# A change to a kernel

A Trainium2 kernel in raw Bass. Each change is traced through the code before it is run; then its result is given, and at the end why.

## The inputs

From the reference program:

~~~python
D_MODEL = 1024
BATCH = 1
SEQ = 256
DEPTH = 2
N_BRANCH = 4
MIX_W = 256
SGU_GROUPS = 4
SGU_CHUNK = 128
N_Q_HEADS = 4
N_KV_HEADS = 2
HEAD_DIM = 64
WINDOW = 128
ROT_DIM = HEAD_DIM // 4
ROPE_THETA = 500000.0
SHORT_CONV = 3
CONFORMER_CONV = 31
N_GROUPS = 4
EXPERTS_PER_GROUP = 4
N_EXPERTS = N_GROUPS * EXPERTS_PER_GROUP
TOP_K = 2
D_EXPERT = 256
EPS = 1e-6
IN_WIDTHS = (MIX_W, MIX_W,
             N_Q_HEADS * HEAD_DIM, N_KV_HEADS * HEAD_DIM, N_KV_HEADS * HEAD_DIM,
             MIX_W, MIX_W, MIX_W,
             MIX_W, MIX_W)
D_IN = sum(IN_WIDTHS)
kernel_name = 'hybrid_gated_branches_hier_moe'
_drawn_inputs = setup_inputs
def setup_inputs(seed: int = 0) -> dict:
    key = jax.random.key(seed)
    ks = jax.random.split(key, 32)
    L = DEPTH
    f32 = jnp.float32
    def nrm(k, shape, scale):
        return jax.random.normal(k, shape, dtype=f32) * scale
    def gain(k, shape):
        return 1.0 + nrm(k, shape, 0.02)
    return {
        'x': nrm(ks[0], (BATCH, SEQ, D_MODEL), 1.0),
        'positions': jnp.broadcast_to(jnp.arange(SEQ, dtype=jnp.int32)[None], (BATCH, SEQ)),
        'norm1_g': gain(ks[1], (L, D_MODEL)),
        'w_in': nrm(ks[2], (L, D_MODEL, D_IN), D_MODEL ** -0.5),
        'sgu_ln_g': gain(ks[3], (L, MIX_W)),
        'sgu_ln_b': nrm(ks[4], (L, MIX_W), 0.02),
        'sgu_w': nrm(ks[5], (L, SGU_GROUPS, SGU_CHUNK, SGU_CHUNK), SGU_CHUNK ** -0.5),
        'sgu_b': gain(ks[6], (L, SGU_GROUPS, SGU_CHUNK)),
        'q_norm_g': gain(ks[7], (L, HEAD_DIM)),
        'k_norm_g': gain(ks[8], (L, HEAD_DIM)),
        'sinks': nrm(ks[9], (L, N_Q_HEADS), 0.5),
        'conv3_w': nrm(ks[10], (L, SHORT_CONV, MIX_W), SHORT_CONV ** -0.5),
        'conv31_w': nrm(ks[11], (L, CONFORMER_CONV, MIX_W), CONFORMER_CONV ** -0.5),
        'conv31_b': nrm(ks[12], (L, MIX_W), 0.02),
        'cnorm_g': gain(ks[13], (L, MIX_W)),
        'cnorm_b': nrm(ks[14], (L, MIX_W), 0.02),
        'w_branch': nrm(ks[15], (L, N_BRANCH, MIX_W, D_MODEL), MIX_W ** -0.5),
        'w_gate': nrm(ks[16], (L, D_MODEL, N_BRANCH * D_MODEL), D_MODEL ** -0.5),
        'b_gate': nrm(ks[17], (L, N_BRANCH * D_MODEL), 0.02),
        'w_o': nrm(ks[18], (L, D_MODEL, D_MODEL), D_MODEL ** -0.5),
        'norm2_g': gain(ks[19], (L, D_MODEL)),
        'w_group': nrm(ks[20], (L, D_MODEL, N_GROUPS), D_MODEL ** -0.5),
        'b_group': nrm(ks[21], (L, N_GROUPS), 0.01),
        'w_expert': nrm(ks[22], (L, D_MODEL, N_EXPERTS), D_MODEL ** -0.5),
        'b_expert': nrm(ks[23], (L, N_EXPERTS), 0.01),
        'w_e_gate': nrm(ks[24], (L, N_EXPERTS, D_MODEL, D_EXPERT), D_MODEL ** -0.5),
        'w_e_up': nrm(ks[25], (L, N_EXPERTS, D_MODEL, D_EXPERT), D_MODEL ** -0.5),
        'w_e_down': nrm(ks[26], (L, N_EXPERTS, D_EXPERT, D_MODEL), D_EXPERT ** -0.5),
    }
def setup_inputs(seed=0):
    import zlib
    import numpy as np
    out = dict(_drawn_inputs(seed))
    spreads = {}
    factors = {'sgu_ln_g': 20.708,
     'sgu_ln_b': 13.836,
     'q_norm_g': 4.017,
     'k_norm_g': 6.623,
     'sinks': 69.518,
     'cnorm_g': 12.097,
     'cnorm_b': 12.986,
     'b_gate': 3.25,
     'b_group': 90.123,
     'b_expert': 20.924,
     'sgu_b': 5.951,
     'norm2_g': 3.518}
    for name, (base, spread) in spreads.items():
        noise = np.random.default_rng([zlib.crc32(name.encode()), seed]).standard_normal(out[name].shape)
        drawn = base * np.exp(spread * noise) if base else spread * noise
        out[name] = __import__('jax').numpy.asarray(drawn.astype(out[name].dtype))
    for name, factor in factors.items():
        out[name] = (out[name] * factor).astype(out[name].dtype)
    return out
~~~

## The kernel

This version passes the check below. Parts that the changes do not touch are left out, as marked.

~~~python
from contextlib import ExitStack
import numpy as np
import concourse.bass as bass
from concourse import mybir
F32 = mybir.dt.float32
F32R = mybir.dt.float32r
I32 = mybir.dt.int32
ALU = mybir.AluOpType
ACT = mybir.ActivationFunctionType
AX = mybir.AxisListType.X
P = 128
EPS = 1e-6
ROPE_THETA = 500000.0
NEG = -1.0e30
RAW = 4
PART = 4
UNIT = 2048
DMAS = 2
def trunk(nc, x_in, positions, norm1_g, w_in, sgu_ln_g, sgu_ln_b, sgu_w, sgu_b, q_norm_g, k_norm_g, sinks,
          conv3_w, conv31_w, conv31_b, cnorm_g, cnorm_b, w_branch, w_gate, b_gate, w_o,
          norm2_g, w_group, b_group, w_expert, b_expert, w_e_gate, w_e_up, w_e_down, out):
    DEPTH, D, D_IN = w_in.shape
    SEQ = x_in.shape[1]
    T = SEQ // P
    KT = D // P
    NBR, MIX = w_branch.shape[1], w_branch.shape[2]
    CT = MIX // P
    GS = sgu_w.shape[1]
    HD = q_norm_g.shape[1]
    NQ = sinks.shape[1]
    NKV = (D_IN - 7 * MIX - NQ * HD) // (2 * HD)
    NH = NQ + NKV
    ROT = HD // 4
    HALF = ROT // 2
    K3, K31 = conv3_w.shape[1], conv31_w.shape[1]
    NG = w_group.shape[2]
    NE = w_expert.shape[2]
    EPG = NE // NG
    F = w_e_gate.shape[3]
    FT = F // P
    NR = NG + NE
# ... lines 42 to 48 left out
    NA, NM = len(units_a), len(units_m)
    assert all(n % r == 0 for n in (NA, NM) for r in (RAW, PART))
    G0, Y0, O0 = 10, 26, 30
    AHEAD = PART - 1
    def width(n, moe):
        kind, _, h = ("gu", 0, 0) if moe else units_a[n]
        return UNIT // 2 if kind == "in_last" or (kind == "out" and h == 1) else UNIT
    class At:
        def __init__(self, l, passes, moe):
            self.l, self.passes, self.moe = l, passes, moe
        def unit(self, n):
            return (self.l + 1) * NA + self.passes * NM + n if self.moe else self.l * NA + self.passes * NM + n
        def ring(self, n):
            return self.unit(n) + 1
        def slot(self, n, ring):
            return n % ring
        def landed(self, n):
            layers = self.l + 1 if self.moe else self.l
            return 16 * DMAS * (layers * (NA // RAW) + self.passes * (NM // RAW) + n // RAW + 1)
    with ExitStack() as ctx:
        def sb(name, shape, dt=F32):
            return ctx.enter_context(nc.sbuf_tensor(name, shape, dt))
        def sem(name):
            return ctx.enter_context(nc.semaphore(name))
# ... lines 73 to 101 left out
        NROW = K31 + 3 + K3
# ... lines 103 to 134 left out
        def take(n):
            at_small[0] += n
            return small[:, at_small[0] - n:at_small[0]]
        r1 = take(24 * T).rearrange("p (i t) -> p i t", t=T)
        r4 = take(12 * T * NG).rearrange("p (i t g) -> p i t g", t=T, g=NG)
        lg = take(T * NR).rearrange("p (t r) -> p t r", t=T)
        cmf = take(T * 8).rearrange("p (t m) -> p t m", t=T)
        cwf = take(NG * 16).rearrange("p (g m) -> p g m", g=NG)
        cwt = take(2 * NG * EPG).rearrange("p (q e) -> p q e", e=EPG)
        cnt = take(4 * NG).rearrange("p (i g) -> p i g", g=NG)
        pr = take(T * NE).rearrange("p (t g e) -> p t g e", t=T, g=NG)
        cmr = sb("cmr", [P, T, 16], F32R)
        tab_f = sb("tab_f", [P, 3, 8])
        tab = sb("tab", [P, 3, 8], I32)
# ... lines 149 to 180 left out
        def merged_part(h, q):
            return h[:, 4 * (q % 2):4 * (q % 2) + 4, P * (q // 2):P * (q // 2) + P]
        bank = [ctx.enter_context(nc.psum_tensor(f"bank{i}", [P, 512], F32)) for i in range(8)]
        landed = [sem(f"landed{i}") for i in range(RAW)]
        hi_done = sem("hi_done")
        split_done = sem("split_done")
# ... lines 187 to 194 left out
        def S(name):
            if name not in names:
                names[name] = sem(name)
            return names[name]
        DVE_STEPS = 157
        class Steps:
            def __init__(self, eng, s):
                self.eng, self.s, self.n = eng, s, 0
                self.base = 0
            def at(self, base):
                self.base, self.n = base, 0
            def do(self, ins):
                ins.then_inc(self.s, 1)
                self.n += 1
                self.eng.wait_ge(self.s, self.base + self.n)
            def mark(self, ins):
                ins.then_inc(self.s, 1)
                self.n += 1
                return self.n
            def upto(self, n):
                self.eng.wait_ge(self.s, self.base + n)
        block = ctx.enter_context(nc.Block())
        @block.sync
        def _(sp):
# ... lines 219 to 222 left out
            def norm_gains(l):
                sp.dma_start(g1[:, :], norm1_g[l].rearrange("(p c) -> p c", c=KT)).then_inc(par_g, 16)
# ... lines 225 to 240 left out
            def row(w, l):
                return w[l].unsqueeze(0).to_broadcast([P, w.shape[1]])
            def router_parameters(l):
                sp.dma_start(wr[:, :, 0:NG], w_group[l].rearrange("(p c) e -> p c e", c=KT)).then_inc(par_r, 16)
                sp.dma_start(wr[:, :, NG:NR], w_expert[l].rearrange("(p c) e -> p c e", c=KT)).then_inc(par_r, 16)
                sp.dma_start(rb[0:NG, :], b_group[l].unsqueeze(1)).then_inc(par_r, 16)
                sp.dma_start(rb[NG:NR, :], b_expert[l].unsqueeze(1)).then_inc(par_r, 16)
                sp.dma_start(g2[:, :], norm2_g[l].rearrange("(p c) -> p c", c=KT)).then_inc(par_r, 16)
# ... lines 249 to 285 left out
            def first_units(at, l):
                for n in range(AHEAD):
                    load(at, n, *units_a[n], l)
# ... lines 289 to 293 left out
            with sp.Fori(0, DEPTH) as l:
                before = sp.value_load(tab[0:1, 0, 7:8], min_val=0, max_val=DEPTH * (NG + 1))
                at = At(l, before, False)
                for n in range(AHEAD, NA):
                    load(at, n, *units_a[n], l)
                with sp.Fori(0, NG - 1) as g:
                    at = At(l, before + g, True)
                    for n, (kind, i, h) in enumerate(units_m):
                        load(at, n, kind, i, h, l, g * EPG + i, table=n == NM - 1)
                npass = sp.value_load(tab[0:1, 0, 6:7], min_val=NG, max_val=NG + 1)
                with sp.Fori(NG - 1, npass) as p:
                    g = sp.value_load(tab[0:1, 0, bass.ds(p, 1)], min_val=0, max_val=NG - 1)
                    at = At(l, before + p, True)
                    for n, (kind, i, h) in enumerate(units_m):
                        load(at, n, kind, i, h, l, g * EPG + i)
                nxt = (l + 1) % DEPTH
                first_units(At(l + 1, before + npass, False), nxt)
                sp.wait_ge(S("x_mid"), 4 * (l + 1))
                norm_gains(nxt)
                mixer_parameters(nxt)
                sp.wait_ge(S("gp_hi"), 2 * (before + l) + 2)
                router_parameters(nxt)
            for t in range(T):
# ... lines 317 to 325 left out
            def step(ins):
                ins.then_inc(pool_consts, 1)
                k[0] += 1
                pool.wait_ge(pool_consts, k[0])
# ... lines 330 to 367 left out
            def power(ready, dst, src, width, done, l):
                pool.wait_ge(S(ready), l + 1)
                g.tensor_tensor(dst, src, mhalf[:, 0:width], ALU.pow).then_inc(S(done), 1)
# ... lines 371 to 386 left out
        def _(act):
            a = nc.scalar
            def hi(at, n):
                slot = at.slot(n, RAW)
                act.wait_ge(landed[slot], at.landed(n))
                act.wait_ge(unit_used, at.ring(n))
                w = width(n, at.moe)
                a.activation(w_hi[:, at.slot(n, PART), 0:w], raw[:, slot, 0:w], ACT.Copy).then_inc(hi_done, 1)
            def used(at, n):
                act.wait_ge(unit_used, at.unit(n) + PART + 1)
            def pass_tokens(half, slot):
                a.activation(g_hi[:, 4 * half:4 * half + 4, :], xg[:, 4 * half:4 * half + 4, bass.ds(slot, P)],
                             ACT.Copy).then_inc(S("gp_hi"), 1)
            def scale_rows(l, n, t):
                act.wait_ge(S(n + "_rs"), l + 1)
                a.activation(xn[:, t, :, :], x[:, t, :].rearrange("q (p c) -> q c p", c=KT), ACT.Identity,
                             scale=rstd[:, t:t + 1]).then_inc(S(n + "_xa"), 1)
            act.wait_ge(S("angles"), 1)
            a.activation(cos_sin[:, :, :, :], rope[:, 0, 0:2, 0:2, :], ACT.Sin).then_inc(S("rope_ready"), 1)
            def square(t):
                a.activation(xn[:, t, :, :].rearrange("p k s -> p (k s)"), x[:, t, :], ACT.Square,
                             accum_out=ssq[:, t:t + 1]).then_inc(S("n1_ssq"), 1)
# ... lines 409 to 416 left out
            with act.Fori(0, DEPTH) as l:
                before = act.value_load(tab[0:1, 0, 7:8], min_val=0, max_val=DEPTH * (NG + 1))
                at = At(l, before, False)
                act.wait_ge(par_g, 16 * (l + 1))
                for k in range(KT):
# ... lines 422 to 424 left out
                act.wait_ge(par_a, 16 * 14 * (l + 1))
                a.activation(bg_hi[:, :], bg_raw[:, :], ACT.Copy).then_inc(S("bg_hi_done"), 1)
                for n in range(AHEAD, 6):
                    hi(at, n)
# ... lines 429 to 437 left out
                for t in range(T):
                    a.activation(qkv[:, t, :], bank[2 + t][:, :], ACT.Copy).then_inc(S("win_act"), 1)
                hi(at, 8)
                hi(at, 9)
                hi(at, 10)
                used(at, 5)
                a.activation(c_b[:, :, :].rearrange("p c s -> p (c s)"), bank[0][:, :], ACT.Copy).then_inc(S("win_act"), 1)
                a.activation(c_gate[:, :, :].rearrange("p c s -> p (c s)"), bank[1][:, :],
                             ACT.Copy).then_inc(S("win_act"), 1)
                hi(at, 11)
                hi(at, 12)
# ... lines 449 to 452 left out
                def gate(b):
                    used(at, G0 + 2 * b + 1)
                    for t in range(T):
                        if b == 6 and t == 0:
                            act.wait_ge(S("o_done"), l + 1)
                        a.activation(gates[:, b, t, :], bank[(2 * b + t + 1) % 4][:, :],
                                     ACT.Sigmoid).then_inc(S("gates_done"), 1)
                hi(at, 14)
                for t in range(T):
                    act.wait_ge(S("qk_tp"), T * l + t + 1)
                    a.activation(qk_t[:, t, :], bank[6 + t][:, 0:384], ACT.Copy).then_inc(S("qk_t_done"), 1)
                hi(at, 15)
                gate(0)
# ... lines 466 to 481 left out
                for i, b in enumerate((7, 4, 5)):
                    act.wait_ge(S("p_tp"), 3 * l + i + 1)
                    a.activation(p_t[:, 4 * i:4 * i + 4, :].rearrange("p a s -> p (a s)"), bank[b][:, :],
                                 ACT.Copy).then_inc(S("p_t_done"), 1)
                hi(at, 22)
                act.wait_ge(S("ya_done"), l + 1)
                a.activation(y_hi[:, 0, :], u_t[:, :], ACT.Copy).then_inc(S("y_hi_done"), 1)
                act.wait_ge(S("yc_done"), l + 1)
                a.activation(y_hi[:, 2, :], yc_out, ACT.Copy).then_inc(S("y_hi_done"), 1)
                hi(at, 23)
                gate(4)
                act.wait_ge(S("o_done"), l + 1)
                a.activation(y_hi[:, 1, :], bank[6][:, :], ACT.Copy).then_inc(S("y_hi_done"), 1)
                hi(at, 24)
                hi(at, 25)
                gate(5)
                hi(at, 26)
                act.wait_ge(S("dc_done"), l + 1)
                a.activation(d_sig[:, :, :].rearrange("p c s -> p (c s)"), d_acc[:, :, :].rearrange("p c s -> p (c s)"),
                             ACT.Square).then_inc(S("dsq_done"), 1)
                hi(at, 27)
                gate(6)
                hi(at, 28)
                gate(7)
                hi(at, 29)
                act.wait_ge(S("dv_done"), l + 1)
                a.activation(dn[1], dn[0], ACT.Ln).then_inc(S("dln_done"), 1)
                act.wait_ge(S("dln_done"), l + 1)
                a.activation(dn[1], dn[1], ACT.Exp, scale=-0.5).then_inc(S("dr0_done"), 1)
                act.wait_ge(S("dx_done"), l + 1)
                for c in range(CT):
                    a.activation(d_sig[:, c, :], d_acc[:, c, :], ACT.Silu, bias=cols[:, c, K31 + 2:K31 + 3],
                                 scale=cols[:, c, K31 + 1:K31 + 2]).then_inc(S("yd_done"), 1)
                act.wait_ge(S("yd_done"), CT * (l + 1))
                a.activation(y_hi[:, 3, :], d_sig[:, :, :].rearrange("p c s -> p (c s)"), ACT.Copy).then_inc(S("y_hi_done"), 1)
                for n in range(30, 33):
                    hi(at, n)
                for q in range(4):
                    act.wait_ge(S("m_tp"), 4 * l + q + 1)
                    a.activation(merged_part(h_hi, q), bank[q][:, :].rearrange("p (k s) -> p k s", k=4),
                                 ACT.Copy).then_inc(S("m_hi_done"), 1)
                for n in range(33, NA):
                    hi(at, n)
                at = At(l, before, True)
                hi(at, 0)
                hi(at, 1)
                for t in range(T):
                    act.wait_ge(S("x_mid"), 4 * l + 2 * t + 2)
                    a.activation(xn[:, t, :, :].rearrange("p k s -> p (k s)"), x[:, t, :], ACT.Square,
                                 accum_out=ssq[:, t:t + 1]).then_inc(S("n2_ssq"), 1)
                scale_rows(l, "n2", 0)
                act.wait_ge(par_r, 16 * 5 * (l + 1))
                for k in (0, 1, 4, 5):
                    act.wait_ge(S("n2_t"), 4 * l + k // 2 + 1)
                    a.activation(h32[:, k, :], bank[4 + k // 2][:, 256 * (k % 2):256 * (k % 2) + 256], ACT.Identity,
                                 scale=g2[:, k:k + 1]).then_inc(S("h32_act"), 1)
                for t in range(T):
                    if t == 0:
                        act.wait_ge(S("n2_xa"), l + 1)
                    else:
                        act.wait_ge(S("n2_xd"), l + 1)
                    a.activation(xt_hi[:, t, :, :], xn[:, t, :, :], ACT.Copy).then_inc(S("xt_hi_done"), 1)
                hi(at, 2)
                act.wait_ge(S("gd_done"), l + 1)
                a.activation(r4[:, 2, :, :].rearrange("p t g -> p (t g)"), r4[:, 1, :, :].rearrange("p t g -> p (t g)"),
                             ACT.Exp).then_inc(S("ge_done"), 1)
                for k in range(KT):
                    act.wait_ge(S("g_tp"), KT * l + k + 1)
                    a.activation(xg[:, k, :], bank[4 + k % 4][:, :], ACT.Identity,
                                 scale=g2[:, k:k + 1]).then_inc(S("g_act"), 1)
                    if k == 3:
                        act.wait_ge(S("dm_done"), l + 1)
                        a.activation(r1[:, 8, :], r1[:, 7, :], ACT.Exp).then_inc(S("x2_done"), 1)
                    if k == 5:
                        act.wait_ge(S("g_act"), KT * l + 4)
                        pass_tokens(0, 0)
                act.wait_ge(S("cmf_done"), l + 1)
                a.activation(cmr[:, :, 0:8], cmf[:, :, :], ACT.Copy).then_inc(S("cm_hi_done"), 1)
                act.wait_ge(S("tab_ready"), l + 1)
                act.wait_ge(S("g_act"), KT * (l + 1))
                pass_tokens(1, 0)
                npass = act.value_load(tab[0:1, 0, 6:7], min_val=NG, max_val=NG + 1)
                with act.Fori(0, npass) as p:
                    tile = act.value_load(tab[0:1, 1, bass.ds(p + 1, 1)], min_val=0, max_val=NG - 1)
                    PP = before + p
                    at = At(l, PP, True)
                    def silu(e):
                        act.wait_ge(unit_used, at.unit((1, 3, 6, 9)[e]) + PART + 1)
                        a.activation(sil[:, e % 2, :], bank[6 + e % 2][:, 0:F], ACT.Silu).then_inc(S("sil_done"), 1)
                    def hidden(e):
                        act.wait_ge(S("hid_tp"), EPG * PP + e + 1)
                        a.activation(hd_hi[:, e % 2, :, :].rearrange("p f s -> p (f s)"), bank[6 + e % 2][:, 0:F],
                                     ACT.Copy).then_inc(S("hd_hi_done"), 1)
                    a.activation(warm[:, 0:1], ones[0:1, 0:1], ACT.Silu)
                    hi(at, 3)
                    hi(at, 4)
                    silu(0)
                    hi(at, 5)
                    hidden(0)
                    hi(at, 6)
                    silu(1)
                    hi(at, 7)
                    hi(at, 8)
                    hidden(1)
                    hi(at, 9)
                    silu(2)
                    hi(at, 10)
                    hi(at, 11)
                    hidden(2)
                    silu(3)
                    pass_tokens(0, tile * P)
                    pass_tokens(1, tile * P)
                    ahead = At(l, PP + 1, True)
                    hi(ahead, 0)
                    hidden(3)
                    hi(ahead, 1)
                    for h in range(2):
                        if h == 0:
                            act.wait_ge(S("y_bank"), PP + 1)
                        else:
                            used(at, 11)
                        a.activation(z_hi[:, 512 * h:512 * h + 512], bank[4 + h][:, :], ACT.Copy).then_inc(S("z_hi_done"), 1)
                    hi(ahead, 2)
                for t in range(T):
                    act.wait_ge(S("x_out"), 2 * T * l + 2 * t + 2)
                    square(t)
                scale_rows(l + 1, "n1", 0)
        @block.vector
        def _(dve):
            v = nc.vector
            step = Steps(dve, dve_step)
            def lo(at, n):
                slot, part = at.slot(n, RAW), at.slot(n, PART)
                dve.wait_ge(hi_done, at.unit(n) + 1)
                w = width(n, at.moe)
                v.tensor_tensor(w_lo[:, part, 0:w], raw[:, slot, 0:w], w_hi[:, part, 0:w].bitcast(F32),
                                ALU.subtract).then_inc(split_done, 1)
            def pass_low(passes, half, slot):
                dve.wait_ge(S("gp_hi"), 2 * passes + half + 1)
                k = slice(4 * half, 4 * half + 4)
                v.tensor_tensor(g_lo[:, k, :], xg[:, k, bass.ds(slot, P)], g_hi[:, k, :].bitcast(F32),
                                ALU.subtract).then_inc(S("gp_lo"), 1)
            def bc(ap, shape, axis):
                return ap.unsqueeze(axis).to_broadcast(shape)
            v.memset(dpad[:, :, 0:K31 - 1], 0.0).then_inc(split_done, RAW)
            v.memset(bx[:, 0, 0:K3 - 1], 0.0).then_inc(unit_used, PART)
            v.memset(bx[:, 1, 0:K3 - 1], 0.0)
# ... lines 629 to 656 left out
            def rstd_input(l, n):
                dve.wait_ge(S(n + "_ssq"), T * (l + 1))
                v.tensor_scalar(ssq[:, :], ssq[:, :], 1.0 / D, EPS, ALU.mult, ALU.add).then_inc(S(n + "_ms"), 1)
            def scale_rows(l, n, t):
                dve.wait_ge(S(n + "_rs"), l + 1)
                v.tensor_scalar(xn[:, t, :, :], x[:, t, :].rearrange("q (p c) -> q c p", c=KT), rstd[:, t:t + 1], None,
                                ALU.mult).then_inc(S(n + "_xd"), 1)
# ... lines 664 to 671 left out
            with dve.Fori(0, DEPTH) as l:
                before = dve.value_load(tab[0:1, 0, 7:8], min_val=0, max_val=DEPTH * (NG + 1))
                step.at(n_first + DVE_STEPS * l)
                at = At(l, before, False)
                for k in range(KT):
                    dve.wait_ge(S("h_hi_done"), KT * l + 2 * (k // 2) + 2)
# ... lines 678 to 840 left out
                def conformer_low():
                    dve.wait_ge(S("y_hi_done"), 4 * (l + 1))
                    v.tensor_tensor(y_lo[:, 3, :], d_sig[:, :, :].rearrange("p c s -> p (c s)"),
                                    y_hi[:, 3, :].bitcast(F32), ALU.subtract).then_inc(S("y_lo_done"), 1)
                def merged_low(q):
                    dve.wait_ge(S("m_hi_done"), 4 * l + q + 1)
                    v.tensor_tensor(merged_part(h_lo, q), bank[q][:, :].rearrange("p (k s) -> p k s", k=4),
                                    merged_part(h_hi, q).bitcast(F32), ALU.subtract).then_inc(S("m_lo_done"), 1)
                def merge(n):
                    dve.wait_ge(S("gates_done"), 16 * l + 4 * n + 4)
                    def add(i):
                        t, h = i // 2, i % 2
                        dst = merged[:, t, 512 * h:512 * h + 512]
                        dve.wait_ge(S("y_evac"), 16 * l + 4 * n + i + 1)
                        if n > 1:
                            dve.wait_ge(S("m_add"), 12 * l + 4 * (n - 2) + i + 1)
                        v.tensor_tensor(dst, dst, gates[:, 2 * n + h, t, :], ALU.add).then_inc(S("m_add"), 1)
# ... lines 858 to 883 left out
                for n in range(32, NA):
                    lo(at, n)
                at_m = At(l, before, True)
                lo(at_m, 0)
                for i in range(4):
# ... lines 889 to 901 left out
                    v.tensor_scalar(h32[:, k, :], bank[4 + k // 2][:, 256 * (k % 2):256 * (k % 2) + 256], g2[:, k:k + 1], None,
                                    ALU.mult).then_inc(S("h32_dve"), 1)
                for t in range(T):
                    dve.wait_ge(S("xt_hi_done"), T * l + t + 1)
                    v.tensor_tensor(xt_lo[:, t, :, :], xn[:, t, :, :], xt_hi[:, t, :, :].bitcast(F32),
                                    ALU.subtract).then_inc(S("xt_lo_done"), 1)
                lo(at, 2)
                dve.wait_ge(S("lt_done"), l + 1)
                v.tensor_scalar(lt[:, :], bank[0][0:NR, 0:SEQ], rb[:, 0:1], None, ALU.add).then_inc(S("lt_sb"), 1)
                dve.wait_ge(S("lg_tp"), l + 1)
                step.do(v.tensor_copy(lg[:, :, :], bank[1][:, 0:T * NR].rearrange("p (t r) -> p t r", t=T)))
                gl = lg[:, :, 0:NG]
                el = lg[:, :, NG:NR].rearrange("p t (g e) -> p t g e", g=NG)
                b4 = lambda ap: bc(ap, [P, T, NG], 2)
                wi = lambda i: bc(widx[:, i, :], [P, T, NG], 1)
                def first_max(dst, val, m, i):
                    step.do(v.tensor_reduce(m, val, AX, ALU.max))
                    step.do(v.tensor_tensor(dst, val, b4(m), ALU.is_equal))
                    step.do(v.tensor_tensor(dst, dst, wi(0), ALU.mult))
                    step.do(v.tensor_reduce(r1[:, i, :], dst, AX, ALU.max))
                    step.do(v.tensor_tensor(dst, dst, b4(r1[:, i, :]), ALU.is_equal))
                goh, gm = r4[:, 0], r1[:, 0]
                first_max(goh, gl, gm, 1)
                v.tensor_copy(r4[:, 3], goh).then_inc(S("goh_done"), 1)
                v.tensor_tensor(r4[:, 1], gl, b4(gm), ALU.subtract).then_inc(S("gd_done"), 1)
                for i, w in ((12, 1), (13, 2)):
                    step.do(v.tensor_tensor(r4[:, 8], goh, wi(w), ALU.mult))
                    step.do(v.tensor_reduce(r1[:, i, :], r4[:, 8], AX, ALU.add))
                dve.wait_ge(S("rank_done"), l + 1)
                step.do(v.tensor_tensor(r4[:, 8], bank[2][:, 0:T * NG].rearrange("p (t g) -> p t g", t=T), goh, ALU.mult))
                step.do(v.tensor_reduce(r1[:, 11, :], r4[:, 8], AX, ALU.add))
                step.do(v.tensor_copy(cnt[:, 0, :], bank[2][:, T * NG:T * NG + NG]))
                rk, ov = r1[:, 11, :], r1[:, 14, :]
                step.do(v.tensor_scalar(ov, rk, float(P), None, ALU.is_ge))
                step.do(v.scalar_tensor_tensor(out=r1[:, 15, :], in0=r1[:, 12, :], scalar=float(P), in1=rk,
                                               op0=ALU.mult, op1=ALU.add))
                step.do(v.scalar_tensor_tensor(out=r1[:, 16, :], in0=r1[:, 13, :], scalar=float(P), in1=rk,
                                               op0=ALU.mult, op1=ALU.subtract))
                step.do(v.scalar_tensor_tensor(out=r1[:, 16, :], in0=r1[:, 16, :], scalar=float(2 * P - 1),
                                               in1=r1[:, 15, :], op0=ALU.add, op1=ALU.subtract))
                step.do(v.tensor_tensor(r1[:, 16, :], r1[:, 16, :], ov, ALU.mult))
                pos = r1[:, 17, :]
                step.do(v.tensor_tensor(pos, r1[:, 15, :], r1[:, 16, :], ALU.add))
                for t in range(T):
                    v.tensor_scalar(sel[:, t, :], iota[:, :], r1[:, 17, t:t + 1], None, ALU.is_equal).then_inc(S("sel_done"), 1)
                for t in range(T):
                    v.tensor_scalar(diag[:, t, :], ident[:, :], r1[:, 17, t:t + 1], None, ALU.mult).then_inc(S("diag_done"), 1)
                step.do(v.tensor_tensor(pr, el, bc(goh, [P, T, NG, EPG], 3), ALU.mult))
                ein, oh1, e2, oh2 = r4[:, 4], r4[:, 5], r4[:, 6], r4[:, 7]
                step.do(v.tensor_reduce(ein, pr.rearrange("p t g e -> p t e g"), AX, ALU.add))
                first_max(oh1, ein, r1[:, 3], 4)
                step.do(v.scalar_tensor_tensor(out=e2, in0=oh1, scalar=NEG, in1=ein, op0=ALU.mult, op1=ALU.add))
                first_max(oh2, e2, r1[:, 5], 6)
                v.tensor_tensor(r1[:, 7, :], r1[:, 5, :], r1[:, 3, :], ALU.subtract).then_inc(S("dm_done"), 1)
                dve.wait_ge(S("ge_done"), l + 1)
                step.do(v.tensor_reduce(r1[:, 9, :], r4[:, 2], AX, ALU.add))
                step.do(v.reciprocal(r1[:, 10, :], r1[:, 9, :]))
                step.do(v.tensor_scalar(cnt[:, 1, :], cnt[:, 0, :], float(P), None, ALU.is_gt))
                step.do(v.tensor_tensor(cnt[:, 2, :], cnt[:, 1, :], widx[:, 1, :], ALU.mult))
                step.do(v.tensor_tensor(cnt[:, 3, :], cnt[:, 1, :], widx[:, 2, :], ALU.mult))
                step.do(v.tensor_reduce(tab_f[:, 0, NG:NG + 1], cnt[:, 2, :], AX, ALU.add))
                step.do(v.tensor_reduce(tab_f[:, 1, NG:NG + 1], cnt[:, 3, :], AX, ALU.add))
                step.do(v.tensor_scalar(tab_f[:, 2, NG:NG + 1], tab_f[:, 1, NG:NG + 1], float(NG), None, ALU.add))
                step.do(v.tensor_reduce(tab_f[:, 0, 6:7], cnt[:, 1, :], AX, ALU.add))
                step.do(v.tensor_scalar(tab_f[:, 0, 6:7], tab_f[:, 0, 6:7], float(NG), None, ALU.add))
                step.do(v.tensor_tensor(tab_f[:, 0, 7:8], tab_f[:, 0, 7:8], tab_f[:, 0, 6:7], ALU.add))
                v.tensor_copy(tab[:, :, :], tab_f[:, :, :]).then_inc(S("tab_ready"), 1)
                dve.wait_ge(S("posb_done"), l + 1)
                v.tensor_copy(posb[:, :], bank[3][:, 0:SEQ]).then_inc(S("posb_read"), 1)
                pass_low(before + l, 0, 0)
                dve.wait_ge(S("x2_done"), l + 1)
                step.do(v.tensor_scalar(r1[:, 18, :], r1[:, 8, :], 1.0, None, ALU.add))
                step.do(v.reciprocal(r1[:, 19, :], r1[:, 18, :]))
                step.do(v.tensor_tensor(r1[:, 20, :], r1[:, 19, :], r1[:, 8, :], ALU.mult))
                step.do(v.tensor_tensor(r1[:, 19, :], r1[:, 19, :], r1[:, 10, :], ALU.mult))
                step.do(v.tensor_tensor(r1[:, 20, :], r1[:, 20, :], r1[:, 10, :], ALU.mult))
                step.do(v.tensor_tensor(r4[:, 9], oh1, b4(r1[:, 19, :]), ALU.mult))
                step.do(v.tensor_tensor(r4[:, 10], oh2, b4(r1[:, 20, :]), ALU.mult))
                step.do(v.tensor_tensor(r4[:, 9], r4[:, 9], r4[:, 10], ALU.add))
                step.do(v.tensor_tensor(cmf[:, :, 4:8], r4[:, 9], b4(ov), ALU.mult))
                v.tensor_tensor(cmf[:, :, 0:4], r4[:, 9], cmf[:, :, 4:8], ALU.subtract).then_inc(S("cmf_done"), 1)
                dve.wait_ge(S("cm_hi_done"), l + 1)
                v.tensor_tensor(cmr[:, :, 8:16], cmf[:, :, :], cmr[:, :, 0:8].bitcast(F32), ALU.subtract).then_inc(S("cm_lo_done"), 1)
                dve.wait_ge(S("cw_done"), l + 1)
                step.do(v.tensor_copy(cwf[:, :, :], bank[4][:, 0:NG * 16].rearrange("p (g n) -> p g n", g=NG)))
                v.tensor_tensor(cwt[:, :, :].rearrange("p (m g) e -> p g m e", m=2),
                                cwf[:, :, 0:8].rearrange("p g (m e) -> p g m e", m=2),
                                cwf[:, :, 8:16].rearrange("p g (m e) -> p g m e", m=2), ALU.add).then_inc(S("cw_read"), 1)
                assert step.n == DVE_STEPS, ("dve steps of a layer", step.n)
                dve.wait_ge(S("cw_read"), l + 1)
                dve.wait_ge(S("tab_ready"), l + 1)
                pass_low(before + l, 1, 0)
                v.memset(sel_t.bitcast(F32), 0.0).then_inc(S("selt_done"), 1)
                npass = dve.value_load(tab[0:1, 0, 6:7], min_val=NG, max_val=NG + 1)
                with dve.Fori(0, npass) as p:
                    tile = dve.value_load(tab[0:1, 1, bass.ds(p, 1)], min_val=0, max_val=NG - 1)
                    tile_next = dve.value_load(tab[0:1, 1, bass.ds(p + 1, 1)], min_val=0, max_val=NG - 1)
                    cw = dve.value_load(tab[0:1, 2, bass.ds(p, 1)], min_val=0, max_val=2 * NG - 1)
                    PP = before + p
                    at = At(l, PP, True)
                    cwf2 = cwt.rearrange("p q e -> p (q e)")
                    def hidden(e):
                        dve.wait_ge(S("sil_done"), EPG * PP + e + 1)
                        v.scalar_tensor_tensor(out=hid[:, e % 2, :], in0=sil[:, e % 2, :],
                                               scalar=cwf2[:, bass.ds(cw * EPG + e, 1)], in1=bank[6 + e % 2][:, F:2 * F],
                                               op0=ALU.mult, op1=ALU.mult).then_inc(S("hid_done"), 1)
                    def hidden_lo(e):
                        dve.wait_ge(S("hd_hi_done"), EPG * PP + e + 1)
                        v.tensor_tensor(hd_lo[:, e % 2, :, :].rearrange("p f s -> p (f s)"), bank[6 + e % 2][:, 0:F],
                                        hd_hi[:, e % 2, :, :].rearrange("p f s -> p (f s)").bitcast(F32),
                                        ALU.subtract).then_inc(S("hd_lo_done"), 1)
                    lo(at, 3)
                    hidden(0)
                    lo(at, 4)
                    hidden_lo(0)
                    lo(at, 5)
                    hidden(1)
                    lo(at, 6)
                    lo(at, 7)
                    hidden_lo(1)
                    lo(at, 8)
                    hidden(2)
                    lo(at, 9)
                    lo(at, 10)
                    hidden_lo(2)
                    lo(at, 11)
                    hidden(3)
                    pass_low(PP + l + 1, 0, tile_next * P)
                    pass_low(PP + l + 1, 1, tile_next * P)
                    hidden_lo(3)
                    ahead = At(l, PP + 1, True)
                    lo(ahead, 0)
                    lo(ahead, 1)
                    dve.wait_ge(S("scattered"), PP + l + 1)
                    v.tensor_scalar(sel_t, posb[:, :], icol[:, bass.ds(tile, 1)], None, ALU.is_equal)
                    for h in range(2):
                        dve.wait_ge(S("z_hi_done"), 2 * PP + h + 1)
                        last = v.tensor_tensor(z_lo[:, 512 * h:512 * h + 512], bank[4 + h][:, :],
                                               z_hi[:, 512 * h:512 * h + 512].bitcast(F32), ALU.subtract)
                    last.then_inc(S("selt_done"), 1)
                    lo(ahead, 2)
                dve.wait_ge(S("scattered"), before + npass + l + 1)
                for i in range(4):
                    xs = x[:, i // 2, 512 * (i % 2):512 * (i % 2) + 512]
                    v.tensor_tensor(xs, bank[i][:, :], xs, ALU.add).then_inc(S("x_out"), 1)
                rstd_input(l + 1, "n1")
                scale_rows(l + 1, "n1", 1)
        @block.tensor
        def _(pe):
            mm = nc.tensor.matmul
            tp = nc.tensor.transpose
            def ready(at, n):
                pe.wait_ge(split_done, at.unit(n) + RAW + 1)
            def three(ps, a2, b2, first, last, shared=False):
                mm(ps, a2[0], b2[0], start=first, stop=False, skip_group_check=shared)
                mm(ps, a2[1], b2[0], start=False, stop=False, skip_group_check=shared)
                return mm(ps, a2[0], b2[1], start=False, stop=last, skip_group_check=shared)
            def parts(at, n, shape, **kw):
                s = at.slot(n, PART)
                return [w[:, s, :].rearrange(shape, **kw) for w in (w_hi, w_lo)]
            def both(pair, *ix):
                return [w[(slice(None),) + ix] for w in pair]
            H = [h_hi, h_lo]
            pe.wait_ge(pool_consts, 25)
            pe.wait_ge(S("tab_zero"), 1)
            with pe.Fori(0, DEPTH) as l:
                before = pe.value_load(tab[0:1, 0, 7:8], min_val=0, max_val=DEPTH * (NG + 1))
                at = At(l, before, False)
                pe.wait_ge(S("n1_xa"), l + 1)
                pe.wait_ge(S("n1_xd"), l + 1)
# ... lines 1072 to 1085 left out
                def tokens(job, b2, k, t, first, last, col=0, n=512, shared=False):
                    return three(bank[job][:, col:col + n], both(H, k, slice(P * t, P * t + P)), b2, first, last, shared)
                def channels(job, wp, k, kk, f, first, last):
                    fb = f % 2
                    return three(bank[job][:, 256 * fb:256 * fb + 256], both(wp, kk, slice(P * f, P * f + P)),
                                 both(H, k), first and fb == 0, last, True)
# ... lines 1092 to 1156 left out
                def score(ps, h, tq, tk):
                    r = slice(HD * (h // 2), HD * (h // 2) + HD)
                    return mm(ps, qk_t[r, tq, P * (h % 2):P * (h % 2) + P], qk_t[r, tk, 2 * P:3 * P], start=True, stop=True)
# ... lines 1160 to 1217 left out
                Y = [y_hi, y_lo]
# ... lines 1219 to 1238 left out
                def merged_tp(t):
                    for k in range(KT):
                        if k % 4 == 0:
                            pe.wait_ge(S("m_add"), 12 * l + 8 + 2 * t + k // 4 + 1)
                        last = tp(bank[2 * t + k // 4][:, P * (k % 4):P * (k % 4) + P], merged[:, t, P * k:P * k + P],
                                  ident[:, :])
                        if k % 4 == 3:
                            last.then_inc(S("m_tp"), 1)
                def project(n, t):
                    _, k0, tiles = units_a[n]
                    pe.wait_ge(S("m_lo_done"), 4 * l + 2 * t + k0 // 4 + 1)
                    ready(at, n)
                    wp = parts(at, n, "p (c m) -> p c m", c=2)
                    for c in range(tiles):
                        k = k0 + c
                        for h in range(2):
                            last = three(bank[4 + 2 * t + h][:, :], both(H, k, slice(P * t, P * t + P)),
                                         both(wp, c, slice(512 * h, 512 * h + 512)), k == 0, k == KT - 1)
                    if t == T - 1:
                        last.then_inc(unit_used, 1)
                    elif n == NA - 1:
                        last.then_inc(S("o_half"), 1)
                merged_tp(0)
                project(O0, 0)
                merged_tp(1)
                project(O0 + 1, 0)
                project(O0, 1)
                project(O0 + 1, 1)
                for n in range(O0 + 2, NA - 2):
                    project(n, 0)
                    project(n, 1)
                project(NA - 2, 0)
                project(NA - 1, 0)
                project(NA - 2, 1)
                project(NA - 1, 1)
                pe.wait_ge(S("n2_xa"), l + 1)
                pe.wait_ge(S("n2_xd"), l + 1)
                for k in range(KT):
                    for t in range(T):
                        c = 256 * (k % 2) + P * t
                        last = tp(bank[4 + k // 2][:, c:c + P], xn[:, t, k, :], ident[:, :])
                    if k % 2:
                        last.then_inc(S("n2_t"), 1)
                pe.wait_ge(par_r, 16 * 5 * (l + 1))
                pe.wait_ge(S("h32_act"), 4 * (l + 1))
                pe.wait_ge(S("h32_dve"), 4 * (l + 1))
                for k in range(KT):
                    last = mm(bank[0][0:NR, 0:SEQ], wr[:, k, :], h32[:, k, :], start=k == 0, stop=k == KT - 1)
                last.then_inc(S("lt_done"), 1)
                pe.wait_ge(S("lt_sb"), l + 1)
                for t in range(T):
                    last = mm(bank[1][:, NR * t:NR * t + NR], lt[:, P * t:P * t + P], ident[0:NR, 0:NR], start=True, stop=True)
                last.then_inc(S("lg_tp"), 1)
                pe.wait_ge(S("goh_done"), l + 1)
                mm(bank[2][:, 0:NG], below[:, :], r4[:, 3, 0, :], start=True, stop=True)
                mm(bank[2][:, NG:2 * NG], below[:, :], r4[:, 3, 1, :], start=True, stop=False)
                mm(bank[2][:, NG:2 * NG], ones[:, :], r4[:, 3, 0, :], start=False, stop=True)
                mm(bank[2][:, 2 * NG:3 * NG], ones[:, :], r4[:, 3, 0, :], start=True, stop=False)
                mm(bank[2][:, 2 * NG:3 * NG], ones[:, :], r4[:, 3, 1, :], start=False, stop=True).then_inc(S("rank_done"), 1)
                pe.wait_ge(S("sel_done"), T * (l + 1))
                pe.wait_ge(S("xt_lo_done"), T * (l + 1))
                for k in range(KT):
                    if k >= 4:
                        pe.wait_ge(S("g_act"), KT * l + k - 4 + 1)
                    for i in range(2 * T):
                        last = mm(bank[4 + k % 4][:, :], (xt_hi, xt_lo)[i % 2][:, i // 2, k, :], sel[:, i // 2, :],
                                  start=i == 0, stop=i == 2 * T - 1)
                    last.then_inc(S("g_tp"), 1)
                    if k == 3:
                        pe.wait_ge(S("diag_done"), T * (l + 1))
                        mm(bank[3][:, 0:SEQ], ones[:, :], diag[:, :, :].rearrange("p t s -> p (t s)"), start=True,
                           stop=True).then_inc(S("posb_done"), 1)
                for i in range(4):
                    if i == 3:
                        pe.wait_ge(S("posb_read"), l + 1)
                    mm(bank[i][:, :], bsel[0:4, 4, :], bsel[0:4, 0:4, :].rearrange("p b s -> p (b s)"), start=True, stop=False,
                       skip_group_check=True)
                pe.wait_ge(S("g_act"), KT * (l + 1))
                pe.wait_ge(S("tab_ready"), l + 1)
                pe.wait_ge(S("cm_lo_done"), l + 1)
                for g in range(NG):
                    for t in range(T):
                        last = mm(bank[4][:, 16 * g:16 * g + 16], sel[:, t, P * g:P * g + P], cmr[:, t, :],
                                  start=t == 0, stop=t == T - 1)
                last.then_inc(S("cw_done"), 1)
                def scatter():
                    for i in range(4):
                        t, h = i // 2, i % 2
                        for zz in (z_hi, z_lo):
                            last = mm(bank[i][:, :], sel_t[:, P * t:P * t + P], zz[:, 512 * h:512 * h + 512],
                                      start=False, stop=zz is z_lo, skip_group_check=True)
                    last.then_inc(S("scattered"), 1)
                npass = pe.value_load(tab[0:1, 0, 6:7], min_val=NG, max_val=NG + 1)
                with pe.Fori(0, npass) as p:
                    PP = before + p
                    at = At(l, PP, True)
                    G = [g_hi, g_lo]
                    HD_ = [hd_hi, hd_lo]
                    def gate_up(e, h, n):
                        if e == 0:
                            pe.wait_ge(S("gp_lo"), 2 * (PP + l) + h + 1)
                        ready(at, n)
                        wp = parts(at, n, "p (w c f) -> p w c f", w=2, c=4)
                        for c in range(4):
                            k = 4 * h + c
                            last = three(bank[6 + e % 2][:, :].rearrange("p (w f) -> p w f", w=2), both(G, k),
                                         [w[:, :, c, :] for w in wp], k == 0, k == KT - 1)
                        last.then_inc(unit_used, 1)
                    def hidden_tp(e):
                        pe.wait_ge(S("hid_done"), EPG * PP + e + 1)
                        for f in range(FT):
                            last = tp(bank[6 + e % 2][:, P * f:P * f + P], hid[:, e % 2, P * f:P * f + P], ident[:, :])
                        last.then_inc(S("hid_tp"), 1)
                    def down(e, n):
                        ready(at, n)
                        pe.wait_ge(S("hd_lo_done"), EPG * PP + e + 1)
                        wp = parts(at, n, "p (c m) -> p c m", c=FT)
                        for h in range(2):
                            if e == EPG - 1 and h == 1:
                                last.then_inc(S("y_bank"), 1)
                            for f in range(FT):
                                last = three(bank[4 + h][:, :], both(HD_, e % 2, f), both(wp, f, slice(512 * h, 512 * h + 512)),
                                             e == 0 and f == 0, e == EPG - 1 and f == FT - 1)
                        last.then_inc(unit_used, 1)
                    gate_up(0, 0, 0)
                    gate_up(0, 1, 1)
                    gate_up(1, 0, 2)
                    hidden_tp(0)
                    gate_up(1, 1, 3)
                    pe.wait_ge(S("selt_done"), PP + l + 1)
                    down(0, 4)
                    gate_up(2, 0, 5)
                    hidden_tp(1)
                    gate_up(2, 1, 6)
                    down(1, 7)
                    gate_up(3, 0, 8)
                    hidden_tp(2)
                    gate_up(3, 1, 9)
                    down(2, 10)
                    hidden_tp(3)
                    scatter()
                    down(3, 11)
                pe.wait_ge(S("selt_done"), before + npass + l + 1)
                scatter()
_INS = ['x', 'positions', 'norm1_g', 'w_in', 'sgu_ln_g', 'sgu_ln_b', 'sgu_w', 'sgu_b', 'q_norm_g', 'k_norm_g', 'sinks',
        'conv3_w', 'conv31_w', 'conv31_b', 'cnorm_g', 'cnorm_b', 'w_branch', 'w_gate', 'b_gate', 'w_o',
        'norm2_g', 'w_group', 'b_group', 'w_expert', 'b_expert', 'w_e_gate', 'w_e_up', 'w_e_down']
def kernel(**inputs):
# ... lines 1387 to 1390 left out
    for name in _INS:
        a = np.ascontiguousarray(inputs[name])
        arrays[f"in_{name}"] = a
        args.append(nc.dram_tensor(f"in_{name}", a.shape, mybir.dt.from_np(a.dtype), kind="ExternalInput").ap())
    args.append(nc.dram_tensor("out_x", inputs["x"].shape, F32, kind="ExternalOutput").ap())
# ... lines 1396 to 1399 left out
~~~

## The check

Each version is built for the chip and then run in the instruction-level simulator with its race detector on. The run must end, and the outputs must be finite and agree with the reference within bounds. A version can fail by a data race, a semaphore race, a deadlock, NaN or inf, wrong values, a read of memory that it has not written, or a refusal by the build. The simulator fills memory that was never written with NaN and refuses most reads of bytes that still belong to an earlier tile. The race detector takes semaphore waits and drains, with what follows from them, as order. Queue order serves between TensorE's matmuls and transposes, except in the row-tile case below; on another engine it does not order a compute instruction's write after an earlier compute instruction's read, whatever the distance. It also counts as data races, when nothing orders them, two engines on one PSUM bank and 32-partition quadrant, reads included; two matmuls from different row tiles of one tiling mode into one bank and quadrant; and two Pool instructions in which different Q7 cores both read or both write the same 16 partitions, the cores being counted from each operand's start partition. A wait on an engine's compute instruction covers its earlier compute instructions. Most reads of SBUF or PSUM bytes last written under another tensor's name are refused, padding included.

## Change 1, to the kernel above

~~~diff
--- before.py
+++ after.py
@@ -555,8 +555,6 @@
                     if k == 5:
                         act.wait_ge(S("g_act"), KT * l + 4)
                         pass_tokens(0, 0)
-                act.wait_ge(S("cmf_done"), l + 1)
-                a.activation(cmr[:, :, 0:8], cmf[:, :, :], ACT.Copy).then_inc(S("cm_hi_done"), 1)
                 act.wait_ge(S("tab_ready"), l + 1)
                 act.wait_ge(S("g_act"), KT * (l + 1))
                 pass_tokens(1, 0)
@@ -968,7 +966,6 @@
                 v.tensor_copy(tab[:, :, :], tab_f[:, :, :]).then_inc(S("tab_ready"), 1)
                 dve.wait_ge(S("posb_done"), l + 1)
                 v.tensor_copy(posb[:, :], bank[3][:, 0:SEQ]).then_inc(S("posb_read"), 1)
-                pass_low(before + l, 0, 0)
                 dve.wait_ge(S("x2_done"), l + 1)
                 step.do(v.tensor_scalar(r1[:, 18, :], r1[:, 8, :], 1.0, None, ALU.add))
                 step.do(v.reciprocal(r1[:, 19, :], r1[:, 18, :]))
@@ -980,6 +977,8 @@
                 step.do(v.tensor_tensor(r4[:, 9], r4[:, 9], r4[:, 10], ALU.add))
                 step.do(v.tensor_tensor(cmf[:, :, 4:8], r4[:, 9], b4(ov), ALU.mult))
                 v.tensor_tensor(cmf[:, :, 0:4], r4[:, 9], cmf[:, :, 4:8], ALU.subtract).then_inc(S("cmf_done"), 1)
+                dve.wait_ge(S("cmf_done"), l + 1)
+                v.tensor_copy(cmr[:, :, 0:8], cmf[:, :, :]).then_inc(S("cm_hi_done"), 1)
                 dve.wait_ge(S("cm_hi_done"), l + 1)
                 v.tensor_tensor(cmr[:, :, 8:16], cmf[:, :, :], cmr[:, :, 0:8].bitcast(F32), ALU.subtract).then_inc(S("cm_lo_done"), 1)
                 dve.wait_ge(S("cw_done"), l + 1)
@@ -990,6 +989,7 @@
                 assert step.n == DVE_STEPS, ("dve steps of a layer", step.n)
                 dve.wait_ge(S("cw_read"), l + 1)
                 dve.wait_ge(S("tab_ready"), l + 1)
+                pass_low(before + l, 0, 0)
                 pass_low(before + l, 1, 0)
                 v.memset(sel_t.bitcast(F32), 0.0).then_inc(S("selt_done"), 1)
                 npass = dve.value_load(tab[0:1, 0, 6:7], min_val=NG, max_val=NG + 1)
@@ -1313,7 +1313,7 @@
                         pe.wait_ge(S("posb_read"), l + 1)
                     mm(bank[i][:, :], bsel[0:4, 4, :], bsel[0:4, 0:4, :].rearrange("p b s -> p (b s)"), start=True, stop=False,
                        skip_group_check=True)
-                pe.wait_ge(S("g_act"), KT * (l + 1))
+                pe.wait_ge(S("g_act"), KT * l + 5)
                 pe.wait_ge(S("tab_ready"), l + 1)
                 pe.wait_ge(S("cm_lo_done"), l + 1)
                 for g in range(NG):
~~~

### Trace

1. Hunks in order.
 - ACT loses the `cmf_done` wait and the Copy from `cmf` into `cmr[:, :, 0:8]`, which incremented `cm_hi_done`.
 - DVE loses the early `pass_low(before + l, 0, 0)` (`gp_hi` wait, `g_lo` write, `gp_lo` increment).
 - DVE gains a `cmf_done` wait and a `tensor_copy` into `cmr[:, :, 0:8]` with the `cm_hi_done` increment.
 - DVE gets `pass_low(before + l, 0, 0)` back after the `cw_read` and `tab_ready` waits.
 - PE's `g_act` wait before the `bank[4]` combine matmuls drops from `KT * (l + 1)` to `KT * l + 5`, that is 8 to 5 at l=0.

2. The moved copy. `cmf` is F32 in SBUF and `cmr` is F32R, of shape [P, 2, 16]. DVE already writes F32R tiles such as `w_lo`. The copy writes columns 0:8 and the subtract writes 8:16, so all 16 columns exist before PE reads `cmr[:, t, :]`. The added wait `dve.wait_ge(S("cmf_done"), l + 1)` covers both `cmf` halves, and the retained `cm_hi_done` wait orders the subtract's read. Each semaphore still gets one increment a layer. For the next layer, DVE has waited `cw_done`, and PE issued that after waiting `cm_lo_done`, so both the old `cmf` and `cmr` reads lie behind the new writes.

3. Step count. Neither `pass_low` nor the copy calls `step.do`, so `DVE_STEPS` stays at 157.

4. Can the moved `pass_low` deadlock? PE's combine needs `g_act`, `tab_ready` and `cm_lo_done`, none of which needs `gp_lo`. ACT's `pass_tokens(0, 0)` and `pass_tokens(1, 0)` do not wait on `gp_lo`. DVE reaches `cw_done` and then issues halves 0 and 1, giving `gp_lo` 1 and 2 for l=0, before=0. No cycle appears.

5. Is `bank[4]` free at `g_act` = 5? ACT reads `bank[4 + k % 4]`: k=0 and k=4 read bank 4, k=5 bank 5, k=6 bank 6, k=7 bank 7. Count 5 is the completion of k=4, and the combine writes only `bank[4]`. ACT's remaining reads are in other banks. That place is safe: `pe.wait_ge(S("g_act"), KT * l + 5)` closes it.

6. What else did the old count of 8 protect? The pass loop writes banks 6 and 7. At l=0, p=0, PP=0, `gate_up(0, 0, 0)` starts with `pe.wait_ge(S("gp_lo"), 2 * (PP + l) + h + 1)`, which is 1, then `ready(at, 0)`, and writes `bank[6 + e % 2]`, bank 6. ACT's k=6 activation reads bank 6 across all 128 partitions. What orders that read before the matmul?
 - `gp_lo` = 1 comes from `pass_low(0, 0, 0)`, which waited `gp_hi` >= 1.
 - `gp_hi` = 1 comes from `pass_tokens(0, 0)`, issued inside `if k == 5`, after the k=5 activation and before k=6. It covers ACT through k=5 only.
 - PE's own `g_act` wait is 5 and covers k=4.

7. Other chains into PE. `tab_ready` and `cm_lo_done` are DVE increments. DVE's ACT waits up to there are `ge_done`, `x2_done` (issued after k=3) and formerly `cm_hi_done` from ACT after k=7; that last one is now DVE's own. `cw_done` is PE's. `ready(at, 0)` needs `split_done` for unit 0, whose `lo(at_m, 0)` ran before the routing work; its high part was `hi(at, 0)`, before ACT's k loop. `posb_read` is DVE. The `npass` load reads SBUF `tab` and carries no wait on ACT. None reaches ACT's k=6.

8. Could the later `pass_low(before + l, 1, 0)` help, since it waits `gp_hi` >= 2 and so all eight `g_act`? Its increment is `gp_lo` = 2, required only by `gate_up(0, 1, 1)`. That covers the bank 7 write in `gate_up(1, 0, 2)`, but comes after the first bank 6 write. At l=1 the same relation holds: `gp_lo` of 2*(PP+1)+1 traces to ACT's k=5. On later passes of a layer the k loop lies behind `hd_lo_done` chains, so only p=0 is exposed.

9. Does timing rescue it? DVE's long combine chain makes ACT likely to be finished, but that is a duration, not a wait. The Trainium skill's PSUM page says that two engines on one bank and quadrant must be semaphore-guarded, with the hardware neither arbitrating nor stalling. Between two engines, the check counts only semaphores and drains, with what follows from them, as order.

10. Weighing. The copy move, counts and bank 4 hold. The removed ACT `cm_hi_done` and the lowered `g_act` count were both edges covering ACT's k=6 read of bank 6; with both gone, PE's first gate/up matmul writes bank 6 unordered with it. Values would most likely still be right, so the forecast is that the race detector reports PE against ACT on `bank6` in the first layer.

Verdict before the run: it fails with a data race (chance of passing: 5 in 100).

### Result

The version failed with a data race.

~~~text
PsumBankConflict: PSUM bank conflict (core 0): PE WRITE(bank6) and the earlier Activation READ(bank6) both use PSUM bank 6, partitions 0-31, and nothing orders them: the earlier instruction is Activation instruction #122 and engine PE is only synchronized with Activation instructions through #121.
Prior Instruction I-1505 : ACT Activation wait:S[g_tp]>=R[Activation_tmp_1502] out=[dt.float32@gates_set+3072:[[8192, 128], [1, 512]]] in=[dt.float32@bank6_set:[[512, 128], [1, 512]], 0, dt.float32@g2_set+6:[[8, 128], [1, 1]], 0] func=ActivationFunctionType.Identity  update:S[g_act]++1
Current Instruction I-4583 :  PE Matmult wait:S[split_done]>=R[PE_tmp_4580] out=[dt.float32@bank6_set:[[512, 128], [1, 512]]] in=[dt.float32r@w_hi_set:[[8192, 128], [1024, 2], [1, 256]], dt.float32r@y_lo_set+1024:[[2048, 128], [1, 128]]] start_tensor_calc=True stop_tensor_calc=False tile_size=(128, 128) tile_position=(0, 0) 
~~~

## Trying a fix

Step 6 found it: Activation #122 (I-1505, `g2_set+6`, so k=6) reads `bank6`, and PE's I-4583 is the starting matmul of `gate_up(0, 0, 0)`. PE's order ends at #121, likely `pass_tokens(0, 0)`. The lowered `g_act` count did it; the full count belongs before the pass loop.

~~~diff
--- before.py
+++ after.py
@@ -1322,4 +1322,5 @@
                                   start=t == 0, stop=t == T - 1)
                 last.then_inc(S("cw_done"), 1)
+                pe.wait_ge(S("g_act"), KT * (l + 1))
                 def scatter():
                     for i in range(4):
~~~

The combine matmuls still start at five evacuations, and the new wait puts ACT's reads for k=5, 6 and 7 before every pass-loop write to banks 5, 6 and 7. It cannot deadlock: all eight `g_tp` increments are already issued by PE, and ACT's evacuations need nothing later from PE. No count changes. The moved copy keeps one `cm_hi_done` a layer. What remains is a hidden fault resting on left-out lines. Chance of passing: 92 in 100.

The patched version passed the check.

The run confirms that the new wait closes the message's pair and shows no second fault; the patched version was not run on a chip. The patch is a cure and keeps every hunk, with the combine matmuls still waiting for five evacuations. The try's "The lowered `g_act` count did it" names half of the cause: with ACT's copy left in place, `cm_lo_done` would still have ordered the k=6 read before PE's write. The patch orders slightly more than needed: count `KT * l + 7` covers bank 6, and the `gp_lo` wait of `gate_up(0, 1, 1)` covers bank 7, so `gate_up(0, 0, 0)` need not have waited for ACT's k=7 read. No other printed place needs mending.

## Why change 1 failed

The deciding rule, from the check and the Trainium skill's PSUM page, is that two engines on one bank and quadrant need semaphore order. Before the change, the full `g_act` count and the ACT copy behind k=7, carried on by `cm_lo_done`, each gave it. On a chip an overlap raises `PSUM_COLLISION` and can spoil the read, and an earlier write would replace the data. Whether the timing ever brings the two together is not run.

The trace in hindsight. Step 6 decided it, with steps 7 and 8 excluding other chains. The result confirms the pair, the bank and the first pass.

Step 7 is false in its list, "DVE's ACT waits up to there are `ge_done`, `x2_done`": DVE also waits `xt_hi_done` and `hi_done` there. Those increments precede ACT's k loop, so the conclusion stands.

Step 10's "Values would most likely still be right" is a guess about timing, not run. The patched version passes with the moved copy, the moved `pass_low`, the unchanged step count and the lowered count before the combine, so step 5's finding on `bank[4]` stands in the check too.

To carry over. When a wait count is lowered because the next write needs only one PSUM bank, list every later access that relied on the old count and trace what still orders each against the other engine's accesses to its bank. Do this especially when the same change moves an instruction whose semaphore carried that engine's order.
